# A change to a kernel

A Trainium2 kernel in raw Bass. Each change is traced through the code before it is run; then its result is given, and at the end why.

## The inputs

From the reference program:

~~~python
D_MODEL = 1024
BATCH = 1
SEQ = 256
DEPTH = 1
HEAD_DIM = 64
NSA_HEADS = 8
NSA_KV_GROUPS = 2
NSA_HPG = NSA_HEADS // NSA_KV_GROUPS
NSA_WIDTH = NSA_HEADS * HEAD_DIM
NSA_KV_COLS = NSA_KV_GROUPS * HEAD_DIM
FOX_HEADS = 8
FOX_WIDTH = FOX_HEADS * HEAD_DIM
CMP_BLOCK = 32
CMP_STRIDE = 16
CMP_HIDDEN = 256
SEL_BLOCK = 64
SEL_TOPN = 16
SEL_Q_BLOCK = 32
WINDOW = 512
Q_BLOCK = 128
N_EXPERTS = 32
TOP_K = 4
D_FF = D_MODEL
SWIGLU_LIMIT = 7.0
SWIGLU_ALPHA = 1.702
RMS_EPS = 1e-6
NEG_INF = -1e30
FORCED_SCORE = 1e9
S1 = NSA_WIDTH
S2 = S1 + 6 * NSA_KV_COLS
S3 = S2 + 3 * NSA_HEADS
S4 = S3 + 3 * FOX_WIDTH
S5 = S4 + FOX_HEADS
D_IN = S5 + 2 * D_MODEL
kernel_name = 'hybrid_nsa_fox_moe_block'
~~~

The reference program's inputs, by name, type and shape:

~~~text
x: float32 [1, 256, 1024]
g_attn: float32 [1, 1024]
w_in: float32 [1, 1024, 4896]
qn_nsa: float32 [1, 64]
kn_cmp: float32 [1, 64]
kn_sel: float32 [1, 64]
kn_win: float32 [1, 64]
pos_cmp_k: float32 [1, 32, 64]
w_ck1: float32 [1, 2048, 256]
b_ck1: float32 [1, 256]
w_ck2: float32 [1, 256, 64]
b_ck2: float32 [1, 64]
pos_cmp_v: float32 [1, 32, 64]
w_cv1: float32 [1, 2048, 256]
b_cv1: float32 [1, 256]
w_cv2: float32 [1, 256, 64]
b_cv2: float32 [1, 64]
b_nsa_gate: float32 [1, 24]
qn_fox: float32 [1, 64]
kn_fox: float32 [1, 64]
b_forget: float32 [1, 8]
w_up_nsa: float32 [1, 512, 1024]
w_up_fox: float32 [1, 512, 1024]
b_merge: float32 [1, 2048]
w_out: float32 [1, 1024, 1024]
g_mlp: float32 [1, 1024]
w_router: float32 [1, 1024, 32]
b_router: float32 [1, 32]
w_e_gate: float32 [1, 32, 1024, 1024]
b_e_gate: float32 [1, 32, 1024]
w_e_up: float32 [1, 32, 1024, 1024]
b_e_up: float32 [1, 32, 1024]
w_e_down: float32 [1, 32, 1024, 1024]
b_e_down: float32 [1, 32, 1024]
~~~

## The kernel

This version passes the check below. Parts that the changes do not touch are left out, as marked.

~~~python
import itertools
from contextlib import ExitStack
import concourse.bass as bass
from concourse import mybir
ALU = mybir.AluOpType
ACT = mybir.ActivationFunctionType
F32 = mybir.dt.float32
F32R = mybir.dt.float32r
I32 = mybir.dt.int32
AX = mybir.AxisListType
P = 128
T = 256
NT = T // P
# ... lines 14 to 16 left out
DE = DH + 1
# ... lines 18 to 20 left out
NC = 16
CMP_BLOCK, CMP_STRIDE = 32, 16
E = 32
C = 64
ROUNDS = T // C
# ... lines 26 to 32 left out
EX_SLOTS = 2 * len(PAIR_ORDER)
IN_HEADS = EX_SLOTS
STEPS = 4
BIASED = 16
SLOPES = [2.0 ** (-8.0 * (h + 1) / HN) for h in range(HN)]
# ... lines 38 to 46 left out
def build(nc, a, out):
    with ExitStack() as ctx:
        def sb(name, shape, dt=F32):
            return ctx.enter_context(nc.sbuf_tensor(name, shape, dt))
        def sem(name):
            return ctx.enter_context(nc.semaphore(name))
        banks = [ctx.enter_context(nc.psum_tensor(f"bank{i}", [P, 512], F32)) for i in range(4)]
        bank45 = ctx.enter_context(nc.psum_tensor("bank45", [P, 2, 512], F32))
        bank67 = ctx.enter_context(nc.psum_tensor("bank67", [P, 2, 512], F32))
        PJ = [banks[0], banks[1]]
# ... lines 57 to 65 stand in the diff
        LOGITS = [banks[0], banks[2]]
        LAST_TURN = [TB[0], banks[2]]
        with ExitStack() as parts:
            w_hi, w_lo = (parts.enter_context(nc.sbuf_tensor(n, [P, KD, 512], F32R)) for n in ("w_hi", "w_lo"))
            hT_hi, hT_lo = (parts.enter_context(nc.sbuf_tensor(n, [P, KD, T], F32R)) for n in ("hT_hi", "hT_lo"))
        ring = sb("ring", [P, EX_SLOTS, 4096])
        with ExitStack() as parts:
            xT_hi, xT_lo = (parts.enter_context(nc.sbuf_tensor(n, [P, KD, T], F32R)) for n in ("xT_hi", "xT_lo"))
        spare = sb("spare", [P, 2, 4096])
        x = sb("x", [P, NT, D])
        with ExitStack() as parts:
            oT_hi = parts.enter_context(nc.sbuf_tensor("oT_hi", [P, 4, 2, T], F32R))
        xn = sb("xn", [P, NT, D])
        rows = ring[:, 7, :]
        with ExitStack() as parts:
            oT_lo = parts.enter_context(nc.sbuf_tensor("oT_lo", [P, 4, 2, T], F32R))
        with ExitStack() as parts:
            parts.enter_context(nc.sbuf_tensor("expert_rows", [P, 1536], F32))
            bias_parts = parts.enter_context(nc.sbuf_tensor("bias_parts", [P, 2, 512], F32R))
            parts.enter_context(nc.sbuf_tensor("expert_values", [P, 2048], F32))
            y_hi = parts.enter_context(nc.sbuf_tensor("y_hi", [P, 512], F32R))
        OT_PLACE = (0, 3, 1, 2)
        heads = sb("heads", [P, 7200])
        hT = heads[:, 4096:6144].rearrange("p (k t) -> p k t", t=T)
        e_bias = heads[:, 2048:3072].rearrange("p (m n) -> p m n", m=2)
        late = ring[:, 6, :]
# ... lines 92 to 98 stand in the diff
        w_c2 = late[:, 1024:1280].rearrange("p (v c n) -> p v c n", v=2, c=2)
        w_r_wide = sb("w_r", [P, KD * E + P - E])
        w_r = w_r_wide[:, 0:KD * E].rearrange("p (k e) -> p k e", e=E)
        ident = sb("ident", [P, P])
        causal = sb("causal", [P, T])
        upto = sb("upto", [P, P])
        before = upto
# ... lines 106 to 109 left out
        slot_no = sb("slot_no", [P, C])
# ... lines 111 to 116 left out
        e_sel = sb("e_sel", [P, 2, 2 * C], F32R)
# ... lines 118 to 143 left out
        def hb(off, n=512):
            return heads[:, off:off + n]
# ... lines 146 to 148 left out
        e_g, e_sig, kept_0, e_h = (hb(2560 + 512 * i) for i in range(4))
# ... lines 150 to 160 left out
        def sm_(n, shape=None, **kw):
# ... lines 162 to 164 left out
            return v.rearrange(shape, **kw) if shape else v
# ... lines 166 to 181 left out
        slot_w = sm_(2)
# ... lines 183 to 193 left out
        cpT = work[:, 1280:1536].rearrange("p (t q) -> p t q", t=NT)
        tmp_up = work[:, 0:T]
        equal = work[:, 256:320].rearrange("p (t e) -> p t e", t=NT)
        count = work[:, 320:384].rearrange("p (t e) -> p t e", t=NT)
        chosen = work[:, 384:448].rearrange("p (t e) -> p t e", t=NT)
# ... lines 199 to 205 stand in the diff
        xT_in = [sem(f"xT_piece_in{i}") for i in range(len(X_PIECES))]
        vec_in, small_in, ebias_in, bdown_in, out_sent = map(sem, (
            "vec_in", "small_in", "ebias_in", "bdown_in", "out_sent"))
        w_c2_in, w_r_in = map(sem, ("w_c2_in", "w_r_in"))
        kv_in = [sem(f"kv_piece_in{i}" + ("_then_down_in_front" if i < 2 else "")) for i in range(4)]
        diag_made, r_spread, h_scaled, hn_hi_made, hn_lo_made = map(sem, (
            "diag_made", "r_spread", "h_scaled", "hn_hi_made", "hn_lo_made"))
        ring_in = [sem(f"ring_in{i}") for i in range(EX_SLOTS)] + [sem("in_heads")]
# ... lines 214 to 246 left out
        hotw_made, hotw_turned, hotT_made = sem("hotw_made"), sem("hotw_turned"), sem("hotT_made")
        half_done = {m: sem(f"expert_{m}_half_done") for m in ("gate", "up", "down")}
        mat_done = {m: sem(f"expert_{m}_done") for m in ("gate", "up", "down")}
        g_made, sig_made, up_read, eh_made, eh_turned, ehT_made = map(sem, (
            "g_made", "sig_made", "up_read", "eh_made", "eh_turned", "ehT_made"))
        y_kept, spread_done, added, rows_added = map(sem, (
            "y_kept", "spread_done", "added", "rows_added"))
# ... lines 254 to 262 stand in the diff
            + [([k[:, t] for t in range(NT)], kT, gain_of(row)) for k, kT, row in ((ks_tok, ksT, R_KS), (kw_tok, kwT, R_KW))]
        N_WIDE = len(WIDE)
        UNITS = [(fk_tok, fkT, 2 * i, gain_of(R_KF)) for i in range(4)] \
            + [(fq_tok, fqT, 2 * i, scaled[:, 20:21]) for i in range(4)]
# ... lines 267 to 273 left out
        block = ctx.enter_context(nc.Block())
# ... lines 275 to 278 left out
        slot_of = {name: RING[i % len(RING)] for i, name in enumerate(in_ring)}
        slot_of["cv1"] = IN_HEADS
        flat, view, arrives, n_in = {}, {}, {}, [0] * (EX_SLOTS + 1)
        for name, k, n in BLOCKS:
            s = slot_of[name]
            place = heads if s == IN_HEADS else ring[:, s, :]
# ... lines 285 to 324 left out
        def keep_low(eng, vec, j, made):
            eng.wait_ge(hi_made, j + 1)
            for w, (k, n) in split_piece(j)[0]:
                last = vec.tensor_tensor(w_lo[:, k, n], w, w_hi[:, k, n], ALU.subtract)
            last.then_inc(made, 1)
        def wait_block(eng, name):
            s, v = arrives[name]
            eng.wait_ge(ring_in[s], v)
        def place_of(m, u):
            return {"gate": 3 * u - 1, "up": 3 * u + 1, "down": 3 * u + 3}[m]
        FIRST_PLACE = {("gate", 0): 1, ("up", 0): 2, ("gate", 1): 3, ("down", 0): 4, ("up", 1): 5, ("gate", 2): 6,
                       ("down", 1): 7, ("up", 2): 8, ("down", 2): 9, ("up", 3): 10}
        IN_SPARE = ("gate", STEPS - 1)
        LAST_PLACE = {("up", STEPS - 1): 9, ("down", STEPS - 2): 10, ("down", STEPS - 1): 11}
# ... lines 339 to 342 left out
        def adds(n):
            if n == 0:
                return 0, 0
            if n == FIRST_PLACE["down", 0]:
                return 32, 32
            return 16, 16 if n < BY_HALVES or n % 3 == 0 else 0
        PER_GROUP = (48, 16)
        def count_at(n, h, base, in_last=False):
# ... lines 351 to 353 left out
            landed = n_in[slots_of(n)[h]] + sum(adds(i)[h] for i in range(n % 4, until + 1, 4)) - PER_GROUP[h]
            if in_last:
                landed += 16 * (n // 4 + 1 + (n % 4 == 3) - (h == 1 and n % 4 in (1, 3)))
            return landed + base * (PER_GROUP[h] // STEPS)
        FIRST_USED = [("gate", 0), ("up", 0), ("gate", 1)]
        INTO_USED = [("up", 0, 1), ("gate", 0, 2), ("up", 1, 1)]
# ... lines 360 to 374 stand in the diff
                sp.dma_start(x[:, t, :], a["x"][0, P * t:P * t + P, :]).then_inc(x_in[t], 16)
            def load_kv(i):
                k0, k1 = KV_PIECES[i]
                sp.dma_start(flat["kv"][:, 512 * k0:512 * k1],
                             a["w_kv"][P * 512 * k0:P * 512 * k1].rearrange("(p n) -> p n", p=P)).then_inc(
                                 (kv_in + [ring_in[slot_of["kv"]]])[i], 16)
# ... lines 381 to 384 left out
            def load(name):
                sp.dma_start(flat[name], a["w_" + name]).then_inc(ring_in[slot_of[name]], 16)
# ... lines 387 to 401 left out
            def source(m, h, e):
                src = a[ex_src[m]][bass.ds(e, 1)] if not isinstance(e, int) else a[ex_src[m]][e:e + 1]
                return src.rearrange("o p n -> p (o n)")[:, 4096 * h:4096 * h + 4096]
            def load_half(m, h, e, n):
                s = slots_of(n)[h]
                sp.dma_start(ring[:, s, :], source(m, h, e)).then_inc(ring_in[s], 16)
            def load_matrix(m, e, n):
# ... lines 409 to 411 left out
                sp.dma_start(ring[:, s:s + 2, :].rearrange("p s n -> p (s n)"), src).then_inc(ring_in[s], 16)
            def load_part(m, h, e, n, i):
                s = slots_of(n)[h]
                part = slice(2048 * i, 2048 * i + 2048)
# ... lines 416 to 424 stand in the diff
                    load_part("down", h, 0, FIRST_PLACE["down", 0], 0)
                for h in range(2):
                    sp.wait_ge(out_done, 2)
                    load_part("down", h, 0, FIRST_PLACE["down", 0], 1)
            def load_as_used(i):
# ... lines 430 to 435 left out
                sp.dma_start(ring[:, s, 2048:4096], source(m, h, e)[:, 2048:4096]).then_inc(second_in[i], 16)
# ... lines 437 to 439 left out
            def first_experts():
                def as_freed(m, e, of, done):
                    for h in range(2):
                        sp.wait_ge((half_done, mat_done)[h][of], done)
# ... lines 444 to 464 left out
                sp.wait_ge(mat_done["down"], 2)
# ... lines 466 to 469 left out
                sp.wait_ge(mat_done["down"], 3)
                load_matrix("up", STEPS, place_of("up", STEPS))
            def expert_body(base, u, last=False):
# ... lines 473 to 475 left out
                if last:
# ... lines 477 to 481 left out
                    if ends:
# ... lines 483 to 487 left out
                        sp.dma_start(ring[:, s, 0:1024 * 3], source("up", 1, E - 1)[:, 0:1024 * 3]).then_inc(ring_in[s], 16)
                        for h in range(2):
                            sp.wait_ge((half_done, mat_done)[h]["down"], prev)
                            s = slots_of(LAST_PLACE["down", u - 1])[h]
                            for i in range(2):
                                part = slice(2048 * i, 2048 * i + 2048)
                                sp.dma_start(ring[:, s, part], source("down", h, e_before)[:, part]).then_inc((ring_in[s], prev_in[h])[i], 16)
# ... lines 495 to 498 left out
                    for h in range(2):
                        sp.wait_ge((half_done, mat_done)[h]["down"], prev)
# ... lines 501 to 509 left out
                sp.wait_ge(mat_done["down"], now)
                load_matrix("up", e_next, place_of("up", u + 1))
            for name, _, _ in BLOCKS:
# ... lines 513 to 518 left out
                elif name == "out1":
                    sp.wait_ge(o_done, 2)
                    for half in range(2):
                        o = 1024 * 3 + 512 * half
                        sp.dma_start(kept_row[half], source("up", 1, E - 1)[:, o:o + 512]).then_inc(kept_in, 16)
# ... lines 524 to 537 left out
            total = sp.value_load(total_i[0:1, 0:1], min_val=E, max_val=ROUNDS * E)
            last_step = sp.value_load(total_i[0:1, 1:2], min_val=E - 1, max_val=ROUNDS * E - 1)
            more = sp.value_load(total_i[0:1, 2:3], min_val=0, max_val=ROUNDS * E - E)
            last_base = sp.snap(sp.to_reg(more + (E - STEPS)), min_val=E - STEPS, max_val=ROUNDS * E - STEPS)
            with sp.If(total > E):
                with sp.Fori(E - STEPS, last_base, STEPS) as base:
                    for u in range(STEPS):
                        expert_body(base, u)
            for u in range(1, STEPS):
                expert_body(last_base, u, True)
# ... lines 548 to 556 stand in the diff
            def step(ins):
                n[0] += 1
                ins.then_inc(pool_step, 1)
                pool.wait_ge(pool_step, n[0])
            step(nc.gpsimd.memset(minus_half, -0.5))
            step(nc.gpsimd.memset(ident[:, :], 0.0))
            nc.gpsimd.affine_select(out=ident[:, :], in_=ident[:, :], compare_op=ALU.not_equal, fill=1.0,
# ... lines 564 to 573 left out
            nc.gpsimd.iota(slot_no[:, :], pattern=[[1, C]], base=0, channel_multiplier=0,
                           allow_small_or_imprecise_dtypes=True)
            nc.gpsimd.iota(round_off[:, :], pattern=[[-C, ROUNDS]], base=-1, channel_multiplier=0,
# ... lines 577 to 588 left out
            def invert():
# ... lines 590 to 592 left out
                nc.gpsimd.tensor_tensor(r, r, minus_half[0:r.shape[0], 0:r.shape[1]], ALU.pow).then_inc(inv_made, 1)
# ... lines 594 to 606 left out
                nc.gpsimd.memset(slopes[:, h:h + 1], SLOPES[h])
            nc.gpsimd.memset(fq_tok[:, :, :, DH:DE], 1.0 / SCALE).then_inc(consts_made, 1)
            for _ in range(N_INV - NT):
                invert()
            for j in LOW_BY_GPSIMD:
# ... lines 612 to 622 stand in the diff
            def step(ins):
                n[0] += 1
                ins.then_inc(a_step, 1)
                act.wait_ge(a_step, n[0])
            def square_rows(t, squares):
# ... lines 628 to 630 left out
            def keep_high(j):
                parts, names = split_piece(j)
                for name in names:
                    wait_block(act, name)
                for w, (k, n) in parts:
                    last = nc.scalar.activation(w_hi[:, k, n], w, ACT.Copy)
                last.then_inc(hi_made, 1)
            def keep_high_x(k):
                act.wait_ge(xT_in[(0, 0, 1, 1, 2, 2, 2, 2)[k]], 16)
                nc.scalar.activation(xT_hi[:, k, :], hT[:, k, :], ACT.Copy, scale=gain_of(R_GA + k)).then_inc(hT_hi_made, 1)
            def keep_high_lead(k):
                act.wait_ge(kv_in[(0, 1, 2, 2, 3, 3)[k]], 16)
                nc.scalar.activation(w_hi[:, k, :], view["kv"][:, k, :], ACT.Copy).then_inc(hi_made, 1)
# ... lines 644 to 650 left out
            def keep_high_normed(i):
                act.wait_ge(h_scaled, i + 1)
                ks = slice(2 * i, 2 * i + 2)
                nc.scalar.activation(hT_hi[:, ks, :], hT[:, ks, :], ACT.Copy).then_inc(hn_hi_made, 1)
            def two(ap):
                return ap.unsqueeze(2).to_broadcast([P, G, 2, DH])
            def keep_unit_a(n):
                act.wait_ge(turned, n + 1)
                if n < N_WIDE:
                    _, dst, gain = WIDE[n]
                    ins = nc.scalar.activation(dst, TB[0][:, 0:T], ACT.Copy, scale=gain)
                else:
                    _, dst, h0, gain = UNITS[n - N_WIDE]
                    ins = nc.scalar.activation(dst[:, h0:h0 + 2, :], TB[0][0:DE, :].rearrange("p (h t) -> p h t", h=2), ACT.Copy,
                                               scale=gain[0:DE, :])
                ins.then_inc(kept_a, 1)
# ... lines 667 to 681 left out
            for i in range(12):
# ... lines 683 to 696 left out
                if b == 0:
# ... lines 698 to 701 left out
                    nc.scalar.activation(sq[i % 2][:, 0:P], ps[:, 256:384], ACT.Square, scale=r).then_inc(proj_read_a, 1)
                elif b == 1:
                    nc.scalar.activation(vw[:, t], ps[:, 128:256].rearrange("p (g d) -> p g d", g=G), ACT.Copy, scale=r)
                    nc.scalar.activation(sq[i % 2][:, 0:P], ps[:, 0:128], ACT.Square, scale=r).then_inc(proj_read_a, 1)
                    if t == 1:
                        act.wait_ge(gates_kept, 2)
                        nc.scalar.activation(gate[:, :, :], gates[:, :, 0:24], ACT.Tanh, scale=0.5).then_inc(gates_tanh, 1)
                        nc.scalar.activation(fa[:, :, :], gates[:, :, 24:32], ACT.Abs).then_inc(f_abs, 1)
                        act.wait_ge(f_abs, 1)
                        nc.scalar.activation(fb[:, :, :], fa[:, :, :], ACT.Exp, scale=-1.0).then_inc(f_exp, 1)
                        act.wait_ge(f_exp, 1)
                        nc.scalar.activation(fa[:, :, :], fb[:, :, :], ACT.Ln, bias=1.0).then_inc(f_ln, 1)
                elif b == 5:
                    nc.scalar.activation(fv[:, t], ps[:, :].rearrange("p (h d) -> p h d", h=HF), ACT.Copy, scale=r).then_inc(proj_read_a, 1)
                else:
                    nc.scalar.activation(sq[i % 2], ps[:, :], ACT.Square, scale=r).then_inc(proj_read_a, 1)
                if i == 7:
                    act.wait_ge(hid_in, 1)
                    nc.scalar.activation(hid_b, hid_b, ACT.Tanh, scale=0.7978845608028654).then_inc(hid_tanh, 1)
# ... lines 721 to 741 left out
            def keep_high_o(mix):
                act.wait_ge(o_done, mix + 1)
                for j in range(2):
                    nc.scalar.activation(oT_hi[:, OT_PLACE[2 * mix + j]], OB[j].rearrange("p (k t) -> p k t", k=2),
                                         ACT.Copy).then_inc(oT_hi_made, 1)
# ... lines 747 to 760 left out
            act.dma_start(b_down, a["b_e_down"][0]).then_inc(bdown_in, 16)
            for c in range(KD):
# ... lines 763 to 765 left out
                nc.scalar.activation(yT_hi[:, c, :], LIFT[c][:, 0:T], ACT.Copy).then_inc(yT_hi_made, 1)
            for kk in range(4, KD):
                act.wait_ge(out_used, kk - 3)
                keep_high(OUT + kk)
                if kk == 5:
                    act.wait_ge(ebias_in, 16)
                    nc.scalar.activation(bias_hi, e_bias[:, :, :], ACT.Copy).then_inc(bias_hi_made, 1)
            for t in range(NT):
# ... lines 774 to 777 left out
                nc.scalar.activation(xn[:, t, :].rearrange("q (h k p) -> q h p k", h=2, p=P),
                                            x[:, t, :].rearrange("q (h p k) -> q h p k", h=2, p=P),
                                            ACT.Copy, scale=rr[:, t:t + 1]).then_inc(xn_ready, 1)
            act.wait_ge(lg_moved, 1)
            nc.scalar.activation(lg[:, :, :], lg[:, :, :], ACT.Exp).then_inc(lg_exp, 1)
            def keep_y(done):
                act.wait_ge(slot_w_made, done)
                act.wait_ge(mat_done["down"], done)
                nc.scalar.activation(y_hi[:, :], banks[3][:, :], ACT.Copy, scale=slot_w[:, 0:1]).then_inc(y_kept, 1)
            def expert(it, first, ends=False):
                act.wait_ge(g_made, it + 1)
                nc.scalar.activation(e_sig, e_g, ACT.Sigmoid, scale=SWISH).then_inc(sig_made, 1)
# ... lines 790 to 793 left out
            total = act.value_load(total_i[0:1, 0:1], min_val=E, max_val=ROUNDS * E)
# ... lines 795 to 797 left out
            last_base = act.snap(act.to_reg(more + (E - STEPS)), min_val=E - STEPS, max_val=ROUNDS * E - STEPS)
            with act.Fori(STEPS, last_base, STEPS) as base:
                for u in range(STEPS):
                    expert(base + u, False)
# ... lines 802 to 816 stand in the diff
            def step(ins):
                n[0] += 1
                ins.then_inc(v_step, 1)
                dve.wait_ge(v_step, n[0])
# ... lines 821 to 830 left out
            def keep_low_x(k):
                dve.wait_ge(hT_hi_made, k + 1)
                nc.vector.scalar_tensor_tensor(out=xT_lo[:, k, :], in0=hT[:, k, :], scalar=gain_of(R_GA + k), in1=xT_hi[:, k, :],
                                               op0=ALU.mult, op1=ALU.subtract).then_inc(hT_lo_made, 1)
# ... lines 835 to 853 left out
            def keep_low_normed(i):
                dve.wait_ge(hn_hi_made, i + 1)
                ks = slice(2 * i, 2 * i + 2)
                nc.vector.tensor_tensor(hT_lo[:, ks, :], hT[:, ks, :], hT_hi[:, ks, :], ALU.subtract).then_inc(hn_lo_made, 1)
# ... lines 858 to 885 left out
            def make_blocks(v):
                dve.wait_ge(kv_turned, v + 1)
                tb = TB[v].rearrange("p (g t) -> p g t", g=G)
                for par in range(2):
                    lo = 64 * par
                    for half in range(2):
# ... lines 892 to 895 left out
                        dst = blk[v][lo:lo + 64, 8 * half:8 * half + 8, :, 0:NC - 1].rearrange("p m g i -> p g i m")
# ... lines 897 to 908 left out
            nc.vector.tensor_tensor(fb[:, :, :], fa[:, :, :], gates[:, :, 24:32], ALU.subtract).then_inc(f_neg, 1)
# ... lines 910 to 946 left out
            def keep_unit(n):
                dve.wait_ge(turned, n + 1)
                if n < N_WIDE:
                    _, dst, gain = WIDE[n]
                    ins = nc.vector.tensor_scalar(dst, TB[1][:, 0:T], gain, None, ALU.mult)
                else:
                    _, dst, h0, gain = UNITS[n - N_WIDE]
                    ins = nc.vector.tensor_scalar(dst[:, h0:h0 + 2, :], TB[1][0:DE, :].rearrange("p (h t) -> p h t", h=2),
                                                  gain[0:DE, :], None, ALU.mult)
                ins.then_inc(kept_v, 1)
# ... lines 957 to 963 left out
            nc.vector.tensor_tensor(before[:, :], upto[:, :], ident[:, :], ALU.subtract).then_inc(order_made, 1)
            nc.vector.tensor_copy(fk_tok[:, :, :, DH], OB[0][:, 0:16].rearrange("p (t h) -> p t h", t=NT)).then_inc(f_placed, 1)
# ... lines 966 to 1008 left out
            nc.vector.tensor_tensor(c3, c3, col(csum, NC), ALU.subtract).then_inc(cs_max, 1)
# ... lines 1010 to 1025 left out
            def row_max(i, u):
                m = 2 * i + u
                mask, scale = causal, (-SLOPES[(i % 4) + 4 * u] if i < 8 else -1.0)
# ... lines 1029 to 1035 left out
            def keep_pT(m):
                dve.wait_ge(p_turned, m + 1)
                nc.vector.tensor_copy(prT[m % 2], TB[m % 2][:, 0:384]).then_inc(pT_made, 1)
# ... lines 1039 to 1051 left out
            def keep_low_o(mix):
                for j in range(2):
                    dve.wait_ge(oT_hi_made, 2 * mix + j + 1)
                    i = OT_PLACE[2 * mix + j]
                    nc.vector.tensor_tensor(oT_lo[:, i], OB[j].rearrange("p (k t) -> p k t", k=2),
                                            oT_hi[:, i], ALU.subtract).then_inc(oT_lo_made, 1)
# ... lines 1058 to 1072 left out
            def keep_low_y(c):
                dve.wait_ge(yT_hi_made, c + 1)
                nc.vector.tensor_tensor(yT_lo[:, c, :], LIFT[c][:, 0:T], yT_hi[:, c, :], ALU.subtract).then_inc(yT_lo_made, 1)
# ... lines 1076 to 1125 left out
            def choose(t):
# ... lines 1127 to 1137 left out
                nc.vector.tensor_tensor(chosen[:, t, :], above[:, t, :], count[:, t, :], ALU.add).then_inc(sel_made, 1)
# ... lines 1139 to 1145 left out
            def keep_first(half):
                for i in range(2):
                    dve.wait_ge(first_gathered, 2 * half + i + 1)
                    c = 4 * half + 2 * i
                    nc.vector.tensor_tensor((ex_lead[0], ex_tail)[half][:, 2 * i:2 * i + 2, :],
                                            FIRST_BANKS[2 * half + i][:, 0:2 * P].rearrange("p (k s) -> p k s", k=2),
                                            col(gain_m[:, c:c + 2], 2 * C), ALU.mult).then_inc(first_rows, 1)
# ... lines 1153 to 1159 left out
            nc.vector.tensor_tensor(lg[:, :, :], logits, top8[:, :, 0:1].to_broadcast([P, NT, E]), ALU.subtract).then_inc(lg_moved, 1)
# ... lines 1161 to 1187 left out
            def expert(it, u, first, ends=False):
                k = [0]
                def chain(ins):
                    k[0] += 1
                    ins.then_inc(v_loop_step, 1)
# ... lines 1193 to 1217 left out
                nc.vector.tensor_scalar(e_g, banks[1][:, :], LIMIT, None, ALU.min).then_inc(g_made, 1)
# ... lines 1219 to 1233 left out
                nc.vector.tensor_scalar(banks[2][:, :], banks[2][:, :], LIMIT, -LIMIT, ALU.min, ALU.max).then_inc(up_read, 1)
# ... lines 1235 to 1237 left out
                chain(nc.vector.scalar_tensor_tensor(out=e_g, in0=banks[2][:, :], scalar=1.0, in1=e_g, op0=ALU.add, op1=ALU.mult))
                nc.vector.tensor_tensor(e_h.rearrange("q (k p) -> q p k", k=4), e_g.rearrange("q (p k) -> q p k", k=4),
                                        e_sig.rearrange("q (p k) -> q p k", k=4), ALU.mult).then_inc(eh_made, 1)
                assert k[0] == CHAIN
            def keep_hot(done, dst, i):
                dve.wait_ge(hotw_turned, done)
                nc.vector.tensor_reduce(slot_w[:, i:i + 1], bank45[:, 1, 0:T], AX.X, ALU.add).then_inc(slot_w_made, 1)
                nc.vector.tensor_scalar(dst[:, :, :], bank45[:, 1, 0:T].rearrange("p (t q) -> p t q", t=NT), 0.0, None,
                                        ALU.is_gt).then_inc(hotT_made, 1)
            def keep_y_low(done):
                dve.wait_ge(y_kept, done)
                nc.vector.scalar_tensor_tensor(out=y_lo[:, :], in0=banks[3][:, :], scalar=slot_w[:, 0:1], in1=y_hi[:, :],
                                               op0=ALU.mult, op1=ALU.subtract).then_inc(y_lo_made, 1)
            def keep_hT(done):
                dve.wait_ge(eh_turned, done)
                nc.vector.tensor_copy(e_hT, bank45[:, 0, :].rearrange("p (k h s) -> p k h s", h=2, s=C)).then_inc(ehT_made, 1)
            def next_sel(it, u):
# ... lines 1255 to 1257 left out
                nc.vector.tensor_copy(e_sel[:, (u + 1) % 2, :].rearrange("p (h s) -> p h s", h=2),
                                      sel.to_broadcast([P, 2, C])).then_inc(sel_ready, 1)
            def keep_x(i, u):
                if u % 2 == 0:
                    dst, c = ex_tail, 4
                else:
                    dst, c = ex_lead[((u + 1) // 2) % 2], 0
                dve.wait_ge(gathered, i)
                nc.vector.tensor_tensor(dst, banks[0][:, :].rearrange("p (k s) -> p k s", s=2 * C),
                                        col(gain_m[:, c:c + 4], 2 * C), ALU.mult).then_inc(ex_made, 1)
            def add_rows(i):
# ... lines 1269 to 1276 stand in the diff
            expert(0, 0, True)
            dve.wait_ge(route_made, 1)
            total = dve.value_load(total_i[0:1, 0:1], min_val=E, max_val=ROUNDS * E)
            for u in range(1, STEPS):
                expert(u, u, False)
            more = dve.value_load(total_i[0:1, 2:3], min_val=0, max_val=ROUNDS * E - E)
            last_base = dve.snap(dve.to_reg(more + (E - STEPS)), min_val=E - STEPS, max_val=ROUNDS * E - STEPS)
            with dve.Fori(STEPS, last_base, STEPS) as base:
                for u in range(STEPS):
                    expert(base + u, u, False)
            for u in range(STEPS):
                expert(last_base + u, u, False, u == STEPS - 1)
            keep_hot(total, last_hotT, 1)
            for i in range(2):
                dve.wait_ge(eh_turned, total + i)
# ... lines 1292 to 1313 stand in the diff
            pe.wait_ge(consts_made, 1)
            for _ in range(12):
                mm(OB[0][:, 0:P], ident[:, :], ident[:, :], start=True, stop=True)
            def project(i, name, n, between={}):
# ... lines 1318 to 1322 left out
                b, q = i // 2, slice(P * t, P * t + P)
# ... lines 1324 to 1341 left out
            def rows_of(u):
                return slice(DH * u, DH * u + DH)
            def turn_heads(n):
# ... lines 1345 to 1349 left out
                else:
                    src, dst, h0, gain = UNITS[n - N_WIDE]
# ... lines 1352 to 1394 left out
            mm(OB[1][:, 0:T], ones[:, :], diag_r.rearrange("p t q -> p (t q)"), start=True, stop=True).then_inc(r_spread, 1)
# ... lines 1396 to 1409 left out
            nc.tensor.transpose(S[0][:, P:2 * P], hid_a, ident[:, :]).then_inc(hid_turned, 1)
# ... lines 1411 to 1414 left out
            mm(OB[0][:, 8:16], upto[:, :], fb[:, 1, :], start=False, stop=True).then_inc(f_summed, 1)
# ... lines 1416 to 1632 left out
            mm(TB[0][:, 0:E], before[:, :], chosen[:, 0, :], start=True, stop=True).then_inc(pos_done, 1)
# ... lines 1634 to 1638 left out
            mm(TB[1][:, 0:E], before[:, :], chosen[:, 1, :], start=False, stop=True).then_inc(pos_done, 1)
# ... lines 1640 to 1659 left out
            def product(m, h, bank, lhs, it, base, u, first=False, in_last=False, between=None):
                in_first = isinstance(base, int)
                n = FIRST_PLACE.get((m, u)) if in_first else place_of(m, u)
                if in_last:
                    n = LAST_PLACE.get((m, u), n)
                if in_first and (m, u) == IN_SPARE:
                    pe.wait_ge(spare_in, 16)
                    w = spare[:, h, :].rearrange("p (k n) -> p k n", k=4)
                else:
                    s = slots_of(n)[h]
                    halves = in_first or m == "down" or (in_last and n not in (-1, 1))
                    by = h if halves else 0
                    pe.wait_ge(ring_in[slots_of(n)[by]], count_at(n, by, base, in_last))
                    w = ring[:, s, :].rearrange("p (k n) -> p k n", k=4)
                if h == 0 and m != "down" and not (first and m == "gate"):
                    pe.wait_ge(sel_ready, it + 1)
                    mm(bank[:, :], e_sel[:, u % 2, :], bias_parts[:, (m == "up") * 1, :], start=True, stop=False)
                for k in range(4):
                    kk = 4 * h + k
                    if between and k == 2:
                        between()
                    if not first and isinstance(base, int) and k == 2 and (m, h, u) in INTO_USED:
                        pe.wait_ge(second_in[INTO_USED.index((m, h, u))], 16)
                    if in_last and (m, u, k) == ("down", STEPS - 2, 2):
                        pe.wait_ge(prev_in[h], 32)
                    if first and m == "gate":
                        pe.wait_ge(first_rows, kk // 2 + 1)
                    kept = in_last and u == STEPS - 1 and (m, kk) == ("up", KD - 1)
                    if kept:
                        pe.wait_ge(kept_in, 32)
                    for half in range(2):
                        last = mm(bank[C * half:C * half + C, :], lhs(kk), kept_row[half] if kept else w[:, k, 512 * half:512 * half + 512],
                                  start=(kk == 0 and m == "down"), stop=(kk == KD - 1))
                    if first and k == 1 and (m, h) != ("up", 1):
                        last.then_inc(quarter_done, 1)
                last.then_inc((half_done, mat_done)[h][m], 1)
            def scatter(i, t, biased_half=None):
                if biased_half == 0 and t == 0:
                    pe.wait_ge(combT_made, 1)
                    pe.wait_ge(bdown_in, 16)
                if t == 0:
                    pe.wait_ge(y_lo_made, i + 1)
                    pe.wait_ge(hotT_made, i + 1)
                    if not (isinstance(i, int) and i == 0):
                        pe.wait_ge(rows_added, i * 2)
                for h in range(2):
                    if t == 1:
                        pe.wait_ge(added, i * 2 + h + 1)
                    if h == biased_half:
                        mm(bank67[:, h, :], combT[:, t, :], b_down[:, 512 * h:512 * h + 512], start=True, stop=False)
                for h in range(2):
                    mm(bank67[:, h, :], hotT[C * h:C * h + C, t, :], y_hi[C * h:C * h + C, :], start=h != biased_half, stop=False)
                for h in range(2):
                    mm(bank67[:, h, :], hotT[C * h:C * h + C, t, :], y_lo[C * h:C * h + C, :], start=False, stop=True).then_inc(spread_done, 1)
# ... lines 1714 to 1718 left out
            def turn_hot(done):
                pe.wait_ge(hotw_made, done)
# ... lines 1721 to 1723 left out
            def turn_h(done):
                pe.wait_ge(eh_made, done)
# ... lines 1726 to 1735 left out
            def expert(base, u, in_last=False, biased=False):
# ... lines 1737 to 1750 left out
                pe.wait_ge(ehT_made, it)
# ... lines 1752 to 1766 left out
            total = pe.value_load(total_i[0:1, 0:1], min_val=E, max_val=ROUNDS * E)
            last_step = pe.value_load(total_i[0:1, 1:2], min_val=E - 1, max_val=ROUNDS * E - 1)
# ... lines 1769 to 1771 left out
            last_base = pe.snap(pe.to_reg(more + (E - STEPS)), min_val=E - STEPS, max_val=ROUNDS * E - STEPS)
# ... lines 1773 to 1778 left out
            with pe.Fori(BIASED + STEPS, last_base, STEPS) as base:
                for u in range(STEPS):
                    expert(base, u)
            for u in range(STEPS - 1):
                expert(last_base, u, True)
            u = STEPS - 1
            it = last_base + u
            LAST_ORDER = [(m, h, back) for m, back in (("gate", 0), ("up", 0), ("down", 1)) for h in range(2)]
            def last_piece(i):
                m, h, back = LAST_ORDER[i]
                bank, rows = {"gate": (banks[1], x_of(u)), "up": (banks[2], x_of(u)), "down": (banks[3], h_of)}[m]
                product(m, h, bank, rows, it - back if back else it, last_base, u - back, False, True)
            pe.wait_ge(g_made, it)
            last_piece(0)
            turn_h(it)
            turn_hot(it)
            for i in range(1, 4):
                last_piece(i)
# ... lines 1797 to 1809 stand in the diff
                w_last.append((slots_of(n)[h], count_at(n, h, last_base, True)))
            def last_product(h, k, c):
                w = ring[:, w_last[h][0], :].rearrange("p (k n) -> p k n", k=4)
                for half in range(2):
                    o = 512 * half + 256 * c
                    last = mm(LAST_DOWN[c][C * half:C * half + C, 256 * c:256 * c + 256], last_hT[:, k, h, :], w[:, k, o:o + 256],
                              start=(h == 0 and k == 0), stop=(h == 1 and k == 3))
                return last
            for h in range(2):
                pe.wait_ge(ring_in[w_last[h][0]], w_last[h][1])
                if h == 0:
                    pe.wait_ge(ehT_made, total + 1)
                for c in range(2):
# ... lines 1823 to 1851 stand in the diff
    def pieces(w, k, cuts):
        w = w.reshape(k, P, -1)
        return np.concatenate([w[k0:k1].transpose(1, 0, 2).reshape(-1) for k0, k1 in cuts])
    v = {name: np.asarray(w)[0] for name, w in v.items()}
# ... lines 1856 to 1862 left out
    out["w_up_nsa"] = v["w_up_nsa"].reshape(G, 4, DH, D).transpose(0, 2, 1, 3).reshape(P, -1)
# ... lines 1864 to 1868 left out
    for r0, name in ((R_GA, "g_attn"), (R_GM, "g_mlp"), (R_PK, "pos_cmp_k"), (R_PV, "pos_cmp_v"), (R_BK1, "b_ck1"), (R_BV1, "b_cv1"),
                     (R_BM, "b_merge")):
        vec[r0:r0 + v[name].size // P] = v[name].reshape(-1, P)
# ... lines 1872 to 1874 left out
        vec[r, 0:DH] = v[name]
    across = np.concatenate([v["b_nsa_gate"], v["b_forget"], v["b_router"]])
    out["vectors"] = np.concatenate([vec.T, np.broadcast_to(across, (P, 64)),
                                     v["g_mlp"].reshape(2, P, 4).transpose(1, 0, 2).reshape(P, KD)], axis=1)
# ... lines 1879 to 1887 stand in the diff
    import concourse.bacc as _bacc
    from concourse import mybir as _mybir
    from concourse.bass_utils import run_bass_kernel_spmd as _run
    nc = _bacc.Bacc("TRN2", target_bir_lowering=False, num_devices=1, dynamic_dma_scratch_size=1024)
    arrays, args = {}, {}
    for name, v in lay_out(_np, inputs).items():
        arrays[f"in_{name}_dram"] = v
        args[name] = nc.dram_tensor(f"in_{name}_dram", v.shape, _mybir.dt.from_np(v.dtype), kind="ExternalInput").ap()
    out = nc.dram_tensor("out_0_dram", inputs["x"].shape, _mybir.dt.float32, kind="ExternalOutput").ap()
# ... lines 1897 to 1899 left out
~~~

## The check

Each version is built for the chip and then run in the instruction-level simulator with its race detector on. The run must end, and the outputs must be finite and agree with the reference within bounds. A version can fail by a data race, a semaphore race, a deadlock, NaN or inf, wrong values, a read of memory that it has not written, or a refusal by the build. The simulator fills memory that was never written with NaN and refuses most reads of bytes that still belong to an earlier tile.

## Change 1, to the kernel above

~~~diff
--- before.py
+++ after.py
@@ -57,9 +57,8 @@
         S = [banks[2], banks[3]]
         TB = [bank45[:, 0, :], bank45[:, 1, :]]
         OB = [bank67[:, 0, :], bank67[:, 1, :]]
-        LAST_BANKS = [[[banks[2], banks[3]], TB], [OB, [banks[0], banks[1]]]]
+        FINAL = [bank67, bank45]
         LAST_DOWN = [banks[1], banks[0]]
-        POOL_ADDS = [(0, 1, 1), (1, 0, 1)]
         PROJ = [bank67[:, 0, :], bank67[:, 1, :], banks[2], banks[3]] + [banks[0], banks[1]] * 4
         LIFT = [banks[0], banks[1], banks[2], banks[3], bank67[:, 0, :], bank67[:, 1, :], banks[0], banks[1]]
         FIRST_BANKS = [banks[2], banks[0], bank67[:, 0, :], bank45[:, 0, :]]
@@ -92,7 +91,8 @@
         with ExitStack() as parts:
             y_lo = parts.enter_context(nc.sbuf_tensor("y_lo", [P, 512], F32R))
             parts.enter_context(nc.sbuf_tensor("hot_rows", [P, 384], F32))
-            hotT, last_hotT = (parts.enter_context(nc.sbuf_tensor(n, [P, NT, P], F32R)) for n in ("hotT", "last_hotT"))
+            hotT = parts.enter_context(nc.sbuf_tensor("hotT", [P, NT, P], F32R))
+            last_hotT = parts.enter_context(nc.sbuf_tensor("last_hotT", [P, NT, P], F32))
         work = sb("work", [P, 2304])
         vcol = sb("vcol", [P, V_ALL])
         scaled = sb("scaled", [P, 21])
@@ -199,7 +199,7 @@
         comb = work[:, 448:512].rearrange("p (t e) -> p t e", t=NT)
         hot = work[:, 1536:1792].rearrange("p (t u s) -> p t u s", t=NT, u=2)
         hotw = work[:, 640:896].rearrange("p (t u s) -> p t u s", t=NT, u=2)
-        by_pool = [hb(2560 + 256 * i, 256) for i in range(2)]
+        y_last = e_g
         combT = work[0:E, 1152:1408].rearrange("p (t q) -> p t q", t=NT)
         logits = work[:, 1472:1536].rearrange("p (t e) -> p t e", t=NT)
         x_in = [sem(f"x_in{t}") for t in range(NT)]
@@ -254,9 +254,11 @@
         y_lo_made, slot_w_made = sem("y_lo_made"), sem("slot_weights_made")
         last_in = [sem(f"last_down_{h}_second_half_in") for h in range(2)]
         prev_in = kv_in[0:2]
-        last_down, last_spread, last_added = sem("last_down_half"), sem("last_spread"), sem("last_added")
+        last_piece_in = sem("last_down_piece_in")
+        last_down, last_spread = sem("last_down_half"), sem("last_spread")
         kept_in = sem("kept_row_in")
-        spread_copied, pool_added = sem("last_spread_copied"), sem("last_added_by_pool")
+        y_by_vector = sem("last_rows_kept_by_vector")
+        out_rows = [sem("first_tile_rows_moved"), sem("second_tile_rows_moved")]
         def gain_of(r):
             return vcol[:, r:r + 1]
         WIDE = [([q_tok[:, t, i] for t in range(NT)], qT[:, i, :], scaled[:, 16 + i:17 + i]) for i in range(4)] \
@@ -360,15 +362,11 @@
         ex_src = {"gate": "w_e_gate", "up": "w_e_up", "down": "w_e_down"}
         def col(ap, n):
             return ap.unsqueeze(2).to_broadcast([ap.shape[0], ap.shape[1], n])
-        xo = x[:, :, :].rearrange("p t (h c n) -> p t h c n", h=2, c=2)
+        def by_half(t):
+            return x[:, t, :].rearrange("p (c h n) -> p h c n", c=2, h=2)
         def send(eng, c, t):
-            done = [[(w in POOL_ADDS) for w in itertools.product(range(2), range(NT), range(2))
-                     if w <= (c, t, 1)].count(by) for by in (False, True)]
-            eng.wait_ge(last_added, done[0])
-            if done[1]:
-                eng.wait_ge(pool_added, done[1])
-            dst = out[0, P * t:P * t + P, :].rearrange("p (h c n) -> p h c n", h=2, c=2)
-            eng.dma_start(dst[:, :, c, :], xo[:, t, :, c, :]).then_inc(out_sent, 16)
+            eng.wait_ge(out_rows[t], c + 1)
+            eng.dma_start(out[0, P * t:P * t + P, 512 * c:512 * c + 512], x[:, t, 512 * c:512 * c + 512]).then_inc(out_sent, 16)
         @block.sync
         def _(sp):
             def load_x(t):
@@ -416,9 +414,10 @@
                 sp.dma_start(ring[:, s, part], source(m, h, e)[:, part]).then_inc(ring_in[s], 16)
             def load_quarters(h):
                 s = slots_of(LAST_PLACE["down", STEPS - 1])[h]
-                for i in range(2):
-                    part = slice(2048 * i, 2048 * i + 2048)
-                    sp.dma_start(ring[:, s, part], source("down", h, E - 1)[:, part]).then_inc((ring_in[s], last_in[h])[i], 16)
+                for o, n, landed in ((0, 2048, ring_in[s]),) + (((2048, 2048, last_in[0]),), ((2048, 1024, last_in[1]),
+                                                                                        (3072, 1024, last_piece_in)))[h]:
+                    part = slice(o, o + n)
+                    sp.dma_start(ring[:, s, part], source("down", h, E - 1)[:, part]).then_inc(landed, 16)
             def load_by_halves():
                 for h in range(2):
                     sp.wait_ge(last_half, 1)
@@ -548,9 +547,11 @@
             sp.wait_ge(mat_done["up"], last_step)
             for h in range(2):
                 load_quarters(h)
-            for c in range(2):
-                send(sp, c, 0)
-            sp.wait_ge(out_sent, 64)
+            for t in range(NT):
+                sp.wait_ge(out_rows[t], 1)
+            sp.dma_start(out[0].rearrange("(t p) n -> p t n", p=P)[:, :, 0:512], x[:, :, 0:512]).then_inc(out_sent, 16)
+            send(sp, 1, 1)
+            sp.wait_ge(out_sent, 48)
         @block.gpsimd
         def _(pool):
             n = [0]
@@ -612,11 +613,6 @@
                 keep_low(pool, nc.gpsimd, j, lo_made)
             for t in range(NT):
                 invert()
-            pool.wait_ge(last_added, 1)
-            for i, (c, t, h) in enumerate(POOL_ADDS):
-                o = 512 * h + 256 * c
-                pool.wait_ge(spread_copied, i + 1)
-                nc.gpsimd.tensor_tensor(x[:, t, o:o + 256], x[:, t, o:o + 256], by_pool[i], ALU.add).then_inc(pool_added, 1)
         @block.scalar
         def _(act):
             n = [0]
@@ -802,15 +798,13 @@
             for u in range(STEPS):
                 expert(last_base + u, False, u == STEPS - 1)
             act.wait_ge(slot_w_made, total)
+            act.wait_ge(last_down, 1)
+            nc.scalar.activation(y_last[:, 0:256], LAST_DOWN[0][:, 0:256], ACT.Copy, scale=slot_w[:, 1:2]).then_inc(y_kept, 1)
             for c in range(2):
-                act.wait_ge(last_down, c + 1)
-                cols = slice(256 * c, 256 * c + 256)
-                nc.scalar.activation(y_hi[:, cols], LAST_DOWN[c][:, cols], ACT.Copy, scale=slot_w[:, 1:2]).then_inc(y_kept, 1)
-            for i, (c, t, h) in enumerate(POOL_ADDS):
-                act.wait_ge(last_spread, 2 * NT * c + 2 * t + h + 1)
-                nc.scalar.activation(by_pool[i], LAST_BANKS[c][t][h][:, 256 * c:256 * c + 256], ACT.Copy).then_inc(spread_copied, 1)
-            for c in range(2):
-                send(act, c, 1)
+                act.wait_ge(last_spread, c + 1)
+                nc.scalar.activation(x[:, 0, 512 * c:512 * c + 512].rearrange("p (h n) -> p h n", h=2),
+                                     FINAL[c][:, :, 0:T], ACT.Copy).then_inc(out_rows[0], 1)
+            send(act, 1, 0)
         @block.vector
         def _(dve):
             n = [0]
@@ -1269,8 +1263,8 @@
                 for j in range(4):
                     t, h = j // 2, j % 2
                     dve.wait_ge(spread_done, i * 4 + j + 1)
-                    ins = nc.vector.tensor_tensor(x[:, t, 512 * h:512 * h + 512], x[:, t, 512 * h:512 * h + 512],
-                                                  bank67[:, j % 2, :], ALU.add)
+                    ins = nc.vector.tensor_tensor(by_half(t)[:, h], by_half(t)[:, h],
+                                                  bank67[:, h, :].rearrange("p (c n) -> p c n", c=2), ALU.add)
                     ins.then_inc(added if t == 0 else rows_added, 1)
             dve.wait_ge(comb_turned, 1)
             nc.vector.tensor_copy(combT, OB[1][0:E, 0:T].rearrange("p (t q) -> p t q", t=NT)).then_inc(combT_made, 1)
@@ -1292,22 +1286,12 @@
                 nc.vector.tensor_copy(last_hT[:, 2 * i:2 * i + 2], LAST_TURN[i][:, 256 * i:256 * i + 256].rearrange(
                     "p (k h s) -> p k h s", h=2, s=C)).then_inc(ehT_made, 1)
             keep_y_low(last_base + (STEPS - 1))
-            add_rows(last_base + (STEPS - 2))
+            dve.wait_ge(last_down, 2)
+            nc.vector.tensor_scalar(y_last[:, 256:512], LAST_DOWN[1][:, 256:512], slot_w[:, 1:2], None, ALU.mult).then_inc(y_by_vector, 1)
             for c in range(2):
-                dve.wait_ge(y_kept, total + c)
-                cols = slice(256 * c, 256 * c + 256)
-                nc.vector.scalar_tensor_tensor(out=y_lo[:, cols], in0=LAST_DOWN[c][:, cols], scalar=slot_w[:, 1:2], in1=y_hi[:, cols],
-                                               op0=ALU.mult, op1=ALU.subtract).then_inc(y_lo_made, 1)
-            dve.wait_ge(rows_added, (last_base + (STEPS - 1)) * 2)
-            for c in range(2):
-                for t in range(NT):
-                    for h in range(2):
-                        if (c, t, h) in POOL_ADDS:
-                            continue
-                        dve.wait_ge(last_spread, 2 * NT * c + 2 * t + h + 1)
-                        o = 512 * h + 256 * c
-                        nc.vector.tensor_tensor(x[:, t, o:o + 256], x[:, t, o:o + 256], LAST_BANKS[c][t][h][:, 256 * c:256 * c + 256],
-                                                ALU.add).then_inc(last_added, 1)
+                dve.wait_ge(last_spread, c + 1)
+                nc.vector.tensor_copy(x[:, 1, 512 * c:512 * c + 512].rearrange("p (h n) -> p h n", h=2),
+                                      FINAL[c][:, :, T:2 * T]).then_inc(out_rows[1], 1)
         @block.tensor
         def _(pe):
             mm = nc.tensor.matmul
@@ -1797,13 +1781,31 @@
             pe.wait_ge(hotT_made, it)
             turn_hot(total)
             pe.wait_ge(ehT_made, it)
+            def add_x(c):
+                for h in range(2):
+                    for t in range(NT):
+                        mm(FINAL[c][:, h, T * t:T * t + T], ident[:, :], by_half(t)[:, h, c, :], start=t == 0, stop=False)
+            def spread_before(c):
+                if c == 0:
+                    pe.wait_ge(y_lo_made, it)
+                    pe.wait_ge(hotT_made, it)
+                for t in range(NT):
+                    for y in (y_hi, y_lo):
+                        for h in range(2):
+                            mm(FINAL[c][:, h, T * t:T * t + T], hotT[C * h:C * h + C, t, :], y[C * h:C * h + C, T * c:T * c + T],
+                               start=False, stop=False)
             last_piece(4)
+            pe.wait_ge(rows_added, (last_base + (STEPS - 2)) * 2)
+            add_x(0)
             for i in range(2):
                 pe.wait_ge(eh_made, total + i)
                 for k in range(2 * i, 2 * i + 2):
                     last = nc.tensor.transpose(LAST_TURN[i][:, P * k:P * k + P], e_h[:, P * k:P * k + P], ident[:, :])
                 last.then_inc(eh_turned, 1)
             last_piece(5)
+            pe.wait_ge(hotT_made, total)
+            pe.wait_ge(ehT_made, total)
+            add_x(1)
             w_last = []
             for h in range(2):
                 n = LAST_PLACE["down", STEPS - 1]
@@ -1823,29 +1825,27 @@
                     last_product(h, 0, c)
                     last_product(h, 1, c)
                 if h == 1:
-                    scatter(it - 1, 1)
+                    spread_before(1)
                 pe.wait_ge(last_in[h], 16)
                 for c in range(2):
                     last_product(h, 2, c)
-                    last = last_product(h, 3, c)
-                    if h == 1:
-                        last.then_inc(last_down, 1)
+                    if h == 0:
+                        last_product(h, 3, c)
                 if h == 0:
-                    scatter(it - 1, 0)
-            pe.wait_ge(hotT_made, total)
+                    spread_before(0)
+            pe.wait_ge(last_piece_in, 16)
             for c in range(2):
-                pe.wait_ge(y_kept, total + c)
-                if c == 1:
-                    pe.wait_ge(rows_added, last_step + last_step)
-                cols = slice(256 * c, 256 * c + 256)
+                last_product(1, 3, c).then_inc(last_down, 1)
+            for c in range(2):
+                if c == 0:
+                    pe.wait_ge(y_kept, total)
+                else:
+                    pe.wait_ge(y_by_vector, 1)
                 for t in range(NT):
                     for h in range(2):
-                        mm(LAST_BANKS[c][t][h][:, cols], last_hotT[C * h:C * h + C, t, :], y_hi[C * h:C * h + C, cols], start=True, stop=False)
-                    if t == 0:
-                        pe.wait_ge(y_lo_made, total + c)
-                    for h in range(2):
-                        mm(LAST_BANKS[c][t][h][:, cols], last_hotT[C * h:C * h + C, t, :], y_lo[C * h:C * h + C, cols],
-                           start=False, stop=True).then_inc(last_spread, 1)
+                        last = mm(FINAL[c][:, h, T * t:T * t + T], last_hotT[C * h:C * h + C, t, :], y_last[C * h:C * h + C, T * c:T * c + T],
+                                  start=False, stop=t == NT - 1)
+                last.then_inc(last_spread, 1)
 def lay_out(np, v):
     def rows(w, k):
         return w.reshape(k, P, -1).transpose(1, 0, 2).reshape(P, -1)
@@ -1879,9 +1879,11 @@
     out["bias_row"] = np.concatenate([v["b_ck2"], v["b_cv2"]])[None]
     out["expert_biases"] = np.concatenate([np.concatenate([v[b][:, 512 * (q // 2):512 * (q // 2) + 512] for q in range(4)], axis=0)
                                            for b in ("b_e_gate", "b_e_up")], axis=1)
+    across_columns = lambda w: w.reshape(w.shape[0], -1, 2, 2, 256).transpose(0, 1, 3, 2, 4).reshape(w.shape)
+    v["w_e_down"] = across_columns(v["w_e_down"])
     for name in ("w_e_gate", "w_e_up", "w_e_down"):
         out[name] = v[name].reshape(E, 2, P, 4 * D).transpose(0, 2, 1, 3).reshape(E, P, -1)
-    out["b_e_down"] = v["b_e_down"][None]
+    out["b_e_down"] = across_columns(v["b_e_down"])[None]
     return {name: np.ascontiguousarray(w) for name, w in out.items()}
 def kernel(**inputs):
     import numpy as _np
~~~

### Trace

1. The hunks in order.
- `LAST_BANKS` and `POOL_ADDS` go; `FINAL = [bank67, bank45]` arrives.
- `last_hotT` changes from F32R to F32, same size.
- `by_pool` goes; `y_last = e_g`, which is `heads[:, 2560:3072]`.
- New semaphores `last_piece_in`, `y_by_vector`, `out_rows[0..1]`; `last_added`, `spread_copied`, `pool_added` go.
- `by_half(t)` views `x` as (c h n); `send` waits on `out_rows[t]`.
- `load_quarters`: half 1 lands in three pieces.
- SP stores columns 0:512 of both tiles, then `send(sp, 1, 1)`, then waits for 48.
- The GpSimd adds go.
- ScalarE writes `y_last[:, 0:256]` and `x[:, 0]`, and sends (1, 0).
- `add_rows` uses `by_half`.
- VectorE drops the last `add_rows`, writes `y_last[:, 256:512]` and `x[:, 1]`.
- TensorE: `add_x`, `spread_before` and the last spread accumulate into `FINAL`.
- Host: `across_columns` on `w_e_down` and `b_e_down`.

2. Layout. `across_columns` puts original column (a, b, n) at position (b, a, n). PSUM half h, column (c, n) therefore holds original column 512c + 256h + n. `by_half` reads `x` as (c h n), the same column. The final copy writes `x[:, t, 512c:512c+512]` as (h n) from `FINAL[c][:, h, T*t:]`, which agrees. The bias gets the same permutation.

3. Counts, with total = 32, last_base = 28, it = 31. `pe.wait_ge(rows_added, (last_base + 2) * 2)` asks 60: `add_rows(0..29)` give two each, so it is met after `add_rows(29)`, if the omitted `expert` lines issue that call during step 30. Step 30 enters through `spread_before`, step 31 through the last spread. Since `added` (t = 0) precedes `rows_added` on VectorE, `x` and bank67 are free for `add_x(0)`. `out_sent` collects 16 + 16 from SP and 16 from ScalarE: 48. `last_piece_in` gets 16 and TensorE waits for it before k = 3, columns 3072:4096. `ring_in[s]` still gets one 16 per half.

4. Written bits in `FINAL[c]`. `add_x` uses `start=t == 0` per bank h: the first matmul clears the bank's bits and writes columns 0:256; t = 1 finds clear bits and overwrites 256:512. The Trainium skill, "PSUM — Partial Sum Buffer", names this idiom as sound for disjoint columns. Does a later `start=True` or transpose hit those banks? `last_piece(5)` starts in banks[3] only at kk = 0, `last_product` starts in banks 1 and 0, the `LAST_TURN` transposes into `TB[0]` are issued before `add_x(1)`. Accumulation holds.

5. `add_x(1)` into `bank45[:, 1]`. `turn_hot(total)` wrote it, `keep_hot(total, last_hotT, 1)` reads it and raises `hotT_made` to 32. `pe.wait_ge(hotT_made, total)` stands before `add_x(1)`. The `tensor_reduce` read precedes that instruction in VectorE's FIFO, so this bank is covered.

6. `add_x(1)` into `bank45[:, 0]`, which is `TB[0]` = `LAST_TURN[0]`. The i = 0 transposes write its columns 0:256 and VectorE copies them to `last_hT`, incrementing `ehT_made`. Does `pe.wait_ge(ehT_made, total)` cover that copy? The passing line `pe.wait_ge(ehT_made, total + 1)` stands before the first use of `last_hT`, so the two copies end at total + 1 = 33. `keep_hT` runs for steps 0..30, giving 31, matching `pe.wait_ge(ehT_made, it)`. The copy of `LAST_TURN[0]` gives 32 = total. The wait is exact.

7. `y_last` over `e_g`. The last reader of `e_g` is the VectorE product that raises `eh_made`; TensorE waits for `eh_made` total + i before the transposes, and `last_down` comes later on TensorE. ScalarE writes after `last_down >= 1`, VectorE after `last_down >= 2`. ScalarE's sigmoid read of `e_g` feeds that product too. The writers touch disjoint columns and read banks 1 and 0 respectively, so no shared bank. When `last_down` is 1, TensorE writes banks[0] while ScalarE reads banks[1]. The spread reads columns 0:256 after `y_kept >= total` (31 from `keep_y`, plus this write) and 256:512 after `y_by_vector`. `slot_w[:, 1:2]` is read on VectorE without a wait on `slot_w_made`; the chain runs `hotT_made`, TensorE, `last_down`, through the following instruction, the same engine's next one. The earlier passing read relied on ScalarE's wait via `y_kept`; here the link to the reduce is by FIFO only unless an omitted wait covers it, so a small doubt stays.

8. `spread_before(0)` waits `y_lo_made >= it`, which follows `y_kept >= 31`; `y_hi`, `y_lo` and `hotT` are then complete and are no longer rewritten. Operands are F32R on both sides, partitions 64h:64h+64. The h = 0 and h = 1 row tiles write different banks. Successive matmuls in one bank use the same row range, apart from the full-array `add_x`, issued far earlier. The last spread pairs F32 `last_hotT` with F32 `y_last`; `add_x` pairs F32 `ident` with F32 `x`. `keep_hot` writing F32 is legal.

9. The final reads. ScalarE: `act.wait_ge(last_spread, c + 1)`, then reads `FINAL[c][:, :, 0:T]`. VectorE: `dve.wait_ge(last_spread, c + 1)`, then reads `FINAL[c][:, :, T:2 * T]`. For c = 0 both are released by `last_spread` = 1. Both read banks 6 and 7, all 128 partitions, ScalarE columns 0:256, VectorE columns 256:512. For c = 1 the same happens in banks 4 and 5. Is there a wait between the two engines? Neither waits on the other's `out_rows`; only SP and `send` do. The Trainium skill, "PSUM — Partial Sum Buffer", states that two engines on one bank and quadrant collide, a ScalarE read against a VectorE read included, and at disjoint columns too. The removed code kept them apart: each (c, t, h) had its own bank in `LAST_BANKS`, and VectorE skipped those in `POOL_ADDS`. The new code packs both tiles into one bank and splits the readers by column, so the two reads are unordered on every schedule and start together.

10. The rest. TensorE's c = 1 spread writes bank45 while c = 0 readers use bank67: distinct. The writes of `x` follow `add_x` through `last_spread`. The SP store of columns 0:512 waits for both `out_rows` at 1; the c = 1 copies write columns 512:1024, disjoint from it. The removed GpSimd block takes only waits on removed semaphores. No wait cycle appears: VectorE's `keep_y_low(31)` needs ScalarE's `keep_y(31)` after `last_piece(5)`, which precedes `spread_before`.

11. Weighing. Layout, counts, written bits and dtypes close on printed lines. The `slot_w` read of step 7 is a possible unordered access. The paired reads of step 9 are certain: two engines in banks 6 and 7, then 4 and 5, with nothing between them. The remaining uncertainty is whether the detector counts a read against a read at disjoint columns as a bank conflict; if not, the version would likely pass. The forecast is a PSUM bank conflict at the first final copy.

Verdict before the run: it fails with a data race (chance of passing: 42 in 100).

### Result

The version failed with a data race.

~~~text
PsumBankConflict: PSUM bank conflict (core 0): Activation READ(bank67) and the earlier DVE READ(bank67) both use PSUM bank 6, partitions 0-31, and nothing orders them: the earlier instruction is DVE instruction #1060 and engine Activation is only synchronized with DVE instructions through #1058.
Prior Instruction I-2708 : DVE TensorCopy wait:S[last_spread]>=1 out=[dt.float32@x_set+1024:[[2048, 128], [1, 512]]] in=[dt.float32@bank67_set+256:[[1024, 128], [512, 2], [1, 256]]]  update:S[second_tile_rows_moved]++1
Current Instruction I-1283 : ACT Activation wait:S[last_spread]>=1 out=[dt.float32@x_set:[[2048, 128], [1, 512]]] in=[dt.float32@bank67_set:[[1024, 128], [512, 2], [1, 256]], 0, 1, 0] func=ActivationFunctionType.Copy  update:S[first_tile_rows_moved]++1
~~~

## Trying a fix

Step 9 found this: DVE #1060, reading `bank67` from 256, and the Activation read from 0 share bank 6 after `last_spread` reaches 1; Activation knows DVE only through #1058. Giving each engine one bank cures both `FINAL` pairs; `send` must then await both engines.

~~~diff
--- before.py
+++ after.py
@@ -366,5 +366,6 @@
             return x[:, t, :].rearrange("p (c h n) -> p h c n", c=2, h=2)
         def send(eng, c, t):
-            eng.wait_ge(out_rows[t], c + 1)
+            for moved in out_rows:
+                eng.wait_ge(moved, c + 1)
             eng.dma_start(out[0, P * t:P * t + P, 512 * c:512 * c + 512], x[:, t, 512 * c:512 * c + 512]).then_inc(out_sent, 16)
         @block.sync
@@ -803,6 +804,6 @@
             for c in range(2):
                 act.wait_ge(last_spread, c + 1)
-                nc.scalar.activation(x[:, 0, 512 * c:512 * c + 512].rearrange("p (h n) -> p h n", h=2),
-                                     FINAL[c][:, :, 0:T], ACT.Copy).then_inc(out_rows[0], 1)
+                nc.scalar.activation(x[:, :, 512 * c:512 * c + 256],
+                                     FINAL[c][:, 0, :].rearrange("p (t n) -> p t n", t=NT), ACT.Copy).then_inc(out_rows[0], 1)
             send(act, 1, 0)
         @block.vector
@@ -1291,6 +1292,6 @@
             for c in range(2):
                 dve.wait_ge(last_spread, c + 1)
-                nc.vector.tensor_copy(x[:, 1, 512 * c:512 * c + 512].rearrange("p (h n) -> p h n", h=2),
-                                      FINAL[c][:, :, T:2 * T]).then_inc(out_rows[1], 1)
+                nc.vector.tensor_copy(x[:, :, 512 * c + 256:512 * c + 512],
+                                      FINAL[c][:, 1, :].rearrange("p (t n) -> p t n", t=NT)).then_inc(out_rows[1], 1)
         @block.tensor
         def _(pe):
~~~

ScalarE now reads banks 6 and 4, VectorE banks 7 and 5, so no final copy shares a bank. Half h of `FINAL[c]` holds columns 512c + 256h of both tiles, which the new views keep. Each store waits for both writers, and `out_sent` still ends at 48. What remains is a fault that the first message hid, in the final stores or in the values; that is a small risk. Chance of passing: 88 in 100.

The patched version passed the check.

The pass confirms that one bank per engine removes the conflict in both `FINAL` pairs and that the counts and values hold; the patched version was not run on a chip. The patch cures the fault and keeps both engines copying at once. It gives up stores that wait for one engine alone: `send` now needs both. The strings `first_tile_rows_moved` and `second_tile_rows_moved` no longer fit what they count.

## Why change 1 failed

The rule comes from the Trainium skill, "PSUM — Partial Sum Buffer": two engines must not use one bank and quadrant at once, read against read and disjoint columns included. Before the change, each (c, t, h) had its own bank in `LAST_BANKS` and one reader. A chip would be harmed too: by that page, overlapping reads raise `PSUM_COLLISION` and mostly return wrong data.

The trace in hindsight. The forecast before the run was right, and step 9 decided it. Step 4 is wrong in one detail: the start in `banks[3]` at kk = 0 belongs to `last_piece(4)`, issued before `add_x(0)`; `last_piece(5)` runs kk = 4 to 7 and starts nothing, so the step's conclusion holds. Steps 3 and 6 rested partly on left-out `expert` lines for the counts 60 and 31, so step 11 was wrong to say that the counts close on printed lines. The result settles step 11's doubt: the detector counts read against read at disjoint columns. Step 7's `slot_w[:, 1:2]` read stands unchanged in the patched version, which passed, so the check accepts it. The failing run stopped at bank 6, so the conflict in banks 4 and 5 was never reported.

To carry over. When a change splits the evacuation of a PSUM tensor between ScalarE and VectorE, work out which banks and quadrants each access pattern touches; a split by column inside one bank and quadrant can collide even for two reads unless something orders them.
